# Conditioned attention and gated-MLP block with product-key expert retrieval

A Trainium2 kernel in raw Bass, and a series of changes to it. Each change is traced through the code, then its result is given.

The kernel runs attention and gated-MLP branches, then picks experts per token by product keys, with the five engine queues and the DMAs ordered by explicit semaphores. For the first 320 tokens the tensor engine builds gates from one-hot products in 80 groups of four tokens; the scalar engine copies them into `staged0`, `staged1` and `staged2`, and the sync queue stores those to `w_dram`. A loop over 128 expert blocks then loads raw weights and gate rows, splits the weights into high and low parts, multiplies, applies gelu and the gates, and multiplies again. The remaining 192 tokens use expert rows that the pool queue gathers into `u_rows` and `v_rows` and that the vector engine accumulates. Most buffers sit at fixed offsets in KB and reuse one another's bytes, so a buffer may be written only after a semaphore has shown that the earlier user of its bytes has ended.

## The inputs

The reference program's inputs, by name, type and shape:

~~~text
x: float32 [1, 512, 1024]
c: float32 [1, 1024]
ada_w: float32 [1, 1024, 6144]
ada_b: float32 [1, 6144]
pre_g1: float32 [1, 1024]
post_g1: float32 [1, 1024]
w_in: float32 [1, 1024, 4608]
gmlp_ln_g: float32 [1, 512]
gmlp_ln_b: float32 [1, 512]
gmlp_w_s: float32 [1, 8, 128, 128]
gmlp_b_s: float32 [1, 8, 128]
rel_bias: float32 [32, 8]
w_branch_attn: float32 [1, 512, 1024]
w_branch_gmlp: float32 [1, 512, 1024]
w_out: float32 [1, 1024, 1024]
pre_g2: float32 [1, 1024]
post_g2: float32 [1, 1024]
peer_w_query: float32 [1, 1024, 1024]
peer_sub_keys: float32 [1, 2, 128, 64]
peer_u: float32 [1, 16384, 1024]
peer_v: float32 [1, 16384, 1024]
~~~

## The kernel

This version passes the check below. Parts that the changes do not touch are left out, as marked.

~~~python
from contextlib import ExitStack
import math
import numpy as np
import concourse.bass as bass
from concourse import mybir
P = 128
D = 1024
S = 512
NT = S // P
KD = D // P
HALF = 512
H, DH = 8, 64
AW = H * DH
GW = D // 2
G, GD = 8, 64
BUCKETS, MAX_DIST = 32, 2048
PH, NK, QD = 8, 128, 128
TOPK = 16
EPS = 1e-6
NEG = -1e30
LOWEST = -3.0e38
F32 = mybir.dt.float32
F32R = mybir.dt.float32r
U32 = mybir.dt.uint32
ALU = mybir.AluOpType
ACT = mybir.ActivationFunctionType
AX = mybir.AxisListType.X
N_ADA, N_IN = 6 * D // HALF, (3 * AW + 2 * GW + 2 * D) // HALF
ADA_FIRST = 4
BLOCKS = [("in", b) for b in range(N_IN)] + [(kind, b) for kind in ("branch", "out") for b in range(2)]
BLOCK_NO = {block: n + ADA_FIRST - 1 for n, block in enumerate(BLOCKS)}
BLOCK_NO |= {("ada", b): b for b in range(ADA_FIRST - 1)}
RING = 3
GRP, XGRP = 4, 2
EXTRA = (1, 3)
PART = 3
ROWS = GRP + XGRP
DT = NT - 1
EX = P // 2
DS = DT * P - EX
STEP = 4
N_STEP = NK // STEP
CORNER = 4
CANDS = CORNER * TOPK + (TOPK - CORNER) * CORNER
EARLY = 32
OWN, SPLIT = NT - 1, NT - 2
POOL_ROWS = 2
SLICES = [(0, 8), (8, NK)]
def bucket_onehot():
    n = (S - 1) - np.arange(2 * S)
    exact = BUCKETS // 2
    nf = np.maximum(n, exact).astype(np.float32)
    large = exact + (np.log(nf / np.float32(exact)) / np.float32(math.log(MAX_DIST / exact))
                     * np.float32(BUCKETS - exact)).astype(np.int32)
    b = np.where(n < exact, n, np.minimum(large, BUCKETS - 1))
    hot = (np.arange(BUCKETS)[:, None] == b[None, :]) & (n >= 0)[None, :]
    return np.concatenate([hot, (n < 0)[None, :]]).astype(np.float32)
GATE_BLK = 5
def gate_jobs(a, b):
    return [("in", GATE_BLK + n // 4, n % 4) for n in range(a, b)]
# ... lines 61 to 67 left out
def gates_before(h):
    at = 4 + 2 * h if h < 4 else 8 + h
    return gate_jobs(at, at + 1)
def gates_behind(h):
    return gate_jobs(5 + 2 * h, 6 + 2 * h) if h < 4 else []
JOBS = {}
# ... lines 74 to 93 left out
BESIDE = [job for t in range(2, NT) for job in [("pq", t, f) for f in range(2)] + [("sc", t, q) for q in range(4)]] \
# ... lines 95 to 101 left out
NORMS = [(0, t) for t in range(NT)] + [(1, 0), (1, 1), (2, 0), (2, 1), (1, 2), (1, 3), (2, 2), (2, 3)]
NORM_NO = {norm: n + 1 for n, norm in enumerate(NORMS)}
def build(nc, x, c, ada_w, ada_b, rows_g, w_in, ln_gb, w_s, b_s, rel, w_branch, w_out, w_query, keys,
  u_exp, u_by_key, v_exp, hot, ident_in, anti_in, out):
    bias_dram = nc.dram_tensor("bias_scratch", [H, 2 * S], F32, kind="Internal").ap()
    ctx = ExitStack()
    with ctx:
        def sb(name, shape, dt=F32):
            return ctx.enter_context(nc.sbuf_tensor(name, shape, dt))
        def sem(name):
            return ctx.enter_context(nc.semaphore(name))
        base_byte = -(-nc.sbuf_base // 64) * 64
        def at(name, kb, shape, dt=F32):
            t = nc.alloc_sbuf_tensor_at(name, shape, dt, offset=base_byte + int(kb * 1024))
            return t[tuple(slice(None) for _ in shape)]
# ... lines 117 to 158 left out
        top_i = at("top_i", 172, [P, 2 * PH, TOPK], U32)
        best = at("best", 173, [P, PH, TOPK])
        shifted = at("shifted", 173.5, [P, 2, P])
        match = at("match", 28, [P, 4 * TOPK, TOPK])
        starts = at("starts", 102.5, [P, P])
        expd = [at(f"expd{e}", kb, [P, P]) for e, kb in enumerate((91.5, 103, 108.5, 109))]
        h2 = [at(f"h2_{t}", kb, [P, D]) for t, kb in enumerate((183.5, 187.5, 183.5))] + [h2_own]
        scores = at("scores", 191.5, [P, 2, PH, 2 * NK])
        early, late = (at(f"lists{e}", kb, [P, 1280]) for e, kb in enumerate((92, 103.5)))
        def places_of(t):
            m = early if t == 0 else late
            return (m[:, 0:384].bitcast(U32).rearrange("p (n h k) -> p n h k", n=3, h=PH),
                    m[:, 384:768].rearrange("p (n h k) -> p n (h k)", n=3, h=PH),
                    m[:, 768:1024].rearrange("p (a s) -> p a s", a=2),
                    m[:, 1024:1280].rearrange("p (n k) -> p n k", n=2 * PH))
        iota_f = small[:, 224:240]
        esum, einv = small[:, 240:248], small[:, 248:256]
        split_at = 183.5
        h2_hi = at("h2_hi", split_at, [P, KD, DS], F32R)
        h2_lo = at("h2_lo", split_at + 10, [P, KD, DS], F32R)
        picksT = at("picksT", 178.5, [P, 3, DS])
        h2x = at("h2x", 203.5, [P, D])
        idx_by = at("idx_by", 182.25, [P, NK // GRP, ROWS], U32)
        ex_picks = at("ex_picks", 183, [P, 2, EX])
        gate_by = at("gate_by", 175.5, [P, NK // GRP, ROWS])
        first_hot1 = [at(f"first_hot1_{r}", kb, [P, 4, P]) for r, kb in enumerate((109.5, 111.5))]
        first_hot2 = [at(f"first_hot2_{r}", kb, [P, 4, P]) for r, kb in enumerate((113.5, 115.5))]
        apart = at("apart", 117.5, [P, 4, P])
        hot1 = [at(f"hot1_{r}", kb, [P, 4, P]) for r, kb in enumerate((163.5, 165.5, 167.5, 169.5))]
        hot2 = [at(f"hot2_{r}", kb, [P, 4, P]) for r, kb in enumerate((24, 26, 171.5, 32))]
        lane_i = at("lane_i", 174.5, [P, P], mybir.dt.int32)
        lane = at("lane", 175, [P, P])
        staged = [at("staged0", 35.5, [P, NK, P]), at("staged1", 99.5, [P, NK, P]), at("staged2", 67.5, [P, NK, EX])]
        u_raw = at("u_raw", 35.5, [P, STEP, KD, P])
        v_raw = at("v_raw", 51.5, [P, STEP, D])
        w_row = at("w_row", 131.5, [P, STEP, DS])
        u_hi = at("u_hi", 137.5, [P, 2, KD, P], F32R)
        u_lo = at("u_lo", 145.5, [P, 2, KD, P], F32R)
        v_hi = at("v_hi", 153.5, [P, 2, D], F32R)
        v_lo = at("v_lo", 161.5, [P, 2, D], F32R)
        gel = at("gel", 169.5, [P, 2, DS])
        gated = at("gated", 172.5, [P, 2, DS])
        g_both = at("g_both", 177, [P, 2, DS, 2], F32R)
        u_rows = at("u_rows", 99.5, [P, ROWS, D])
        v_rows = at("v_rows", 67.5, [P, ROWS, D])
        acc_x = at("acc_x", 24, [P, D])
        fold = at("fold", 91.5, [P, 2, EX])
        y_out = at("y_out", 99.5, [P, DT, D])
        y_parts = at("y_parts", 111.5, [P, D])
        junk3 = at("junk3", 115.5, [P, D])
        tiny = small[:, 224:256]
        idx_u, idx_v = tiny[:, 0:ROWS].bitcast(U32), tiny[:, ROWS:2 * ROWS].bitcast(U32)
        dots, dots_gelu, coef = (tiny[:, n * ROWS:(n + 1) * ROWS] for n in (2, 3, 4))
        y_sq, y_rstd = tiny[:, 0:7], tiny[:, 7:11]
        def y_bank(t, f):
            return (banks[2 * t + f] if t < DT - 1 else banks[6 + f])[:, :]
        def mod(row):
            return gate2[:, :] if row == 5 else mods5[:, row, :]
        def cols(a, n=1):
            return small[:, a:a + n]
# ... lines 219 to 231 left out
        def prob(h, i):
            at = [0, 128, 384, 768][i]
            return probs[:, h % 2, at:at + P * (i + 1)]
        banks = [ctx.enter_context(nc.psum_tensor(f"bank{i}", [P, HALF], F32)) for i in range(8)]
        bank_full = [sem(f"bank_full{i}") for i in range(8)]
        bank_free = [sem(f"bank_free{i}") for i in range(8)]
        def bank(*job):
            return banks[PLACES[job][0]]
        def take(eng, *job):
            eng.wait_ge(bank_full[PLACES[job][0]], PLACES[job][1] + 1)
            return bank(*job)
        def free(*job):
            return bank_free[PLACES[job][0]]
        def last_of(jobs):
            return {PLACES[job][0]: PLACES[job][1] + 1 for job in sorted(jobs, key=JOBS.get)}
        def stored(eng, *jobs):
            for b, n in last_of(jobs).items():
                eng.wait_ge(bank_free[b], n)
        def multiplied(eng, *jobs):
            for b, n in last_of(jobs).items():
                eng.wait_ge(bank_full[b], n)
        def group(kind):
            return [j for j in JOBS if j[0] == kind]
        x_in = [sem(f"x_in{t}") for t in range(NT)]
# ... lines 256 to 292 left out
        w_dram = nc.dram_tensor("w_scratch", [P, NK, DS], F32, kind="Internal").ap()
        DS_GROUPS = P // 4
        ALL_GROUPS = DS // 4
        v_rows_by = v_exp.rearrange("(i b) d -> b i d", b=NK)
        def turn(j, q):
            return j // STEP + 1
        class Blocks:
            def __init__(self, array, axis):
                self.array, self.axis = array, axis
            def __getitem__(self, b):
                at_b = slice(b, b + 1) if isinstance(b, int) else bass.ds(b, 1)
                if self.axis == 0:
                    return self.array[at_b].rearrange("o p n -> (o p) n")
                return self.array[:, at_b].rearrange("p o n -> p (o n)")
        u_blocks, v_blocks, w_rows = Blocks(u_by_key, 0), Blocks(v_rows_by, 0), Blocks(w_dram, 1)
        def blk(n):
            return ring[:, n % RING]
# ... lines 310 to 318 left out
        def w_src(kind, b):
            return sources[kind][:, b * HALF:(b + 1) * HALF].rearrange("(k p) n -> p k n", p=P)
        def last_reader(kind, b):
            return {"ada": ("ada", b), "in": ("in", b, 3), "branch": ("bg", NT - 1, b), "out": ("y", NT - 1, b)}[kind]
        block = ctx.enter_context(nc.Block())
        @block.sync
        def _(sp):
            sp.dma_start(ccol, c).then_inc(c_in, 16)
            ring_blocks = [("ada", b) for b in range(ADA_FIRST - 1)] + BLOCKS
            def load(n):
                kind, b = ring_blocks[n]
                if n >= RING:
                    multiplied(sp, last_reader(*ring_blocks[n - RING]))
                sp.dma_start(blk(n), w_src(kind, b)).then_inc(blk_in[n % RING], 16)
# ... lines 333 to 374 left out
            for b in range(2):
                sp.dma_start(wq[:, b], w_query[:, b * HALF:(b + 1) * HALF].rearrange("(k p) n -> p k n", p=P))\
                    .then_inc(wq_in, 16)
            def load_experts(q, b):
                sp.dma_start(u_raw[:, q].rearrange("p k e -> p (k e)"), u_blocks[b]).then_inc(u_raw_in[q], 16)
                sp.dma_start(v_raw[:, q], v_blocks[b]).then_inc(v_raw_in[q], 16)
            def load_gates(q, b):
                sp.dma_start(w_row[:, q], w_rows[b]).then_inc(w_row_in[q], 16)
            def store_gates(t, lo, hi, signal):
                sp.wait_ge(w_staged, min(DS_GROUPS * (t + 1), ALL_GROUPS))
                n = min(P, DS - t * P)
                sp.dma_start(w_dram[:, lo:hi, t * P:t * P + n], staged[t][:, lo:hi, 0:n]).then_inc(signal, 16)
            sp.wait_ge(scores_read, NT)
            for half in range(2):
                sp.dma_start(h2x[half * EX:(half + 1) * EX], h2[SPLIT][EX:P]).then_inc(h2x_in, 16)
            sp.wait_ge(picks_ready, SPLIT + 1)
            sp.wait_ge(ex_ready, 1)
            for half in range(2):
                rows, cut = slice(half * EX, (half + 1) * EX), slice(half * EX, (half + 1) * EX)
                sp.dma_start(ex_picks[rows, 0], starts[EX:P, cut]).then_inc(ex_in, 16)
                sp.dma_start(ex_picks[rows, 1], picks[SPLIT][EX:P, 2, cut]).then_inc(ex_in, 16)
            store_gates(0, 0, NK, w_stored[0])
            sp.wait_ge(w_stored[0], 16)
            for q in range(STEP):
                load_experts(q, q)
            store_gates(1, 0, NK, w_stored[1])
            store_gates(2, *SLICES[0], w_slice[0])
            sp.wait_ge(w_stored[1], 16)
            sp.wait_ge(w_slice[0], 16)
            for q in range(STEP):
                load_gates(q, q)
            store_gates(2, *SLICES[1], w_slice[1])
            def refill(n, q):
                b = n * STEP + q
                sp.wait_ge(u_lo_done, b + 1)
                sp.wait_ge(v_lo_done, b + 1)
                sp.wait_ge(gated_done, b + 1)
                load_experts(q, b + STEP)
                load_gates(q, b + STEP)
            for q in range(STEP):
                refill(0, q)
            for q in range(1, len(SLICES)):
                sp.wait_ge(w_slice[q], 16)
            with sp.Fori(1, N_STEP - 1) as n:
                for q in range(STEP):
                    refill(n, q)
            sp.wait_ge(out_ready, 1)
            sp.dma_start(out[0, OWN * P:(OWN + 1) * P, :], acc0).then_inc(out_stored, 16)
            for t in range(DT):
                for f in range(2):
# ... lines 425 to 429 left out
        def _(pool):
            chain = [0]
            def link(ins):
                chain[0] += 1
                ins.then_inc(pool_chain, 1)
                pool.wait_ge(pool_chain, chain[0])
            def norm(k, t):
                pool.wait_ge(sq_ready, NORM_NO[k, t])
                link(pool.tensor_scalar(ms(k, t), sumsq(k, t), 1.0 / D, EPS, ALU.mult, ALU.add))
                pool.tensor_tensor(rstd(k, t), ms(k, t), mhalf, ALU.pow).then_inc(rstd_ready, 1)
# ... lines 440 to 461 left out
            for k, t in NORMS[NT:2 * NT]:
                norm(k, t)
            pool.memset(one, 1.0).then_inc(pool_const, 1)
            link(pool.iota(lane_i, pattern=[[1, P]], base=0, channel_multiplier=0))
            pool.tensor_copy(lane, lane_i).then_inc(pool_const, 1)
            for k, t in NORMS[2 * NT:3 * NT]:
                norm(k, t)
# ... lines 469 to 478 left out
            def gather_u(n, part):
                gather(n, part, u_exp, u_rows, idx_u, idx_u_set, u_rows_in)
            def gather_v(n, part):
                gather(n, part, v_exp, v_rows, idx_v, idx_v_set, v_rows_in)
            def gate_rows(n, g, to, token, some):
                slots = 2 if len(some) == 4 else 4
                if not isinstance(g, int) or g >= 2:
                    pool.wait_ge(w_full, g - (slots - 1))
                    pool.nop().then_inc(pool_passed, 1)
                if not isinstance(n, int) or n:
                    pool.wait_ge(hot2_pool, n)
                    pool.nop().then_inc(pool_passed, 1)
                four = slice(token, token + 4) if isinstance(token, int) else bass.ds(token, 4)
                pool.tensor_copy(four_picks, picksT[:, 1:3, four]).then_inc(picks_copied, 1)
                pool.wait_ge(picks_copied, n + 1)
                pool.nop().then_inc(pool_passed, 1)
# ... lines 495 to 501 left out
            for g in range(EARLY):
                gate_rows(g, g, first_hot2[g % 2], 4 * g, range(4))
            stored(pool, ("kT", 1), ("kT", 2))
            with pool.Fori(EARLY // 4, ALL_GROUPS // 4) as m:
                for n in range(2):
                    gate_rows(m * 2 + (EARLY // 2 + n), m * 4 + (2 * n + 1), hot2[2 * n + 1], m * 16 + (8 * n + 4),
                              range(4 - POOL_ROWS, 4))
            multiplied(pool, *group("h2T"))
            pool.wait_ge(idx_ready, 1)
            pool.wait_ge(w_stored[1], 16)
            for part in range(2):
                gather_u(0, part)
            pool.wait_ge(w_slice[0], 16)
            pool.wait_ge(w_slice[1], 16)
            for part in range(2):
                gather_v(0, part)
# ... lines 518 to 538 left out
        def _(pe):
            def start(*job):
                if PLACES[job][1]:
                    pe.wait_ge(free(*job), PLACES[job][1])
                return bank(*job)
            def full(last, *job):
                last.then_inc(bank_full[PLACES[job][0]], 1)
            def arrived(*block):
                return landed(pe, *block)
            def product(job, pairs):
                o = start(*job)
                for k, (a, b) in enumerate(pairs):
                    last = pe.matmul(o[:, :], a, b, start=(k == 0), stop=(k == len(pairs) - 1))
                full(last, *job)
            def transposes(job, blocks):
                o = start(*job)
                for k, a in enumerate(blocks):
                    last = pe.transpose(o[:, k * P:(k + 1) * P], a, ident[:, :])
                full(last, *job)
            pe.wait_ge(hot_in, 16)
            pe.wait_ge(rel_in, 16)
            for f in range(2):
                o = start("ext", f)
                full(pe.matmul(o[0:H, :], rel_sb, hot_sb[:, f * HALF:(f + 1) * HALF], start=True, stop=True),
                     "ext", f)
            pe.wait_ge(cond_ready, KD)
            for b in range(ADA_FIRST):
                w = arrived("ada", b)
# ... lines 567 to 573 left out
            def project(*jobs):
                for _, b, j in jobs:
                    w = arrived("in", b)
                    cut = slice(j * P, (j + 1) * P)
                    product(("in", b, j), [(w[:, k, cut], hT[:, k, :]) if b < 2 else (hT[:, k, cut], w[:, k, :])
                                           for k in range(KD)])
# ... lines 580 to 586 left out
            for n in range(2 * GATE_BLK):
                for job in in_and_ada(n):
                    if job[0] == "in":
                        project(job)
                    elif job[0] == "ada":
                        pe.wait_ge(cond_ready, KD + 1)
                        pe.wait_ge(chunks_summed, job[1] - ADA_FIRST + 1)
                        product(job, [(cond[:, 0, :], sums[:, job[1] % 2])])
# ... lines 595 to 640 left out
            def mixer_out(t):
                stored(pe, ("mT", t, 0), ("mT", t, 1))
                for f in range(2):
                    product(("y", t, f), [(mT[:, k, t * P:(t + 1) * P], wo[f][:, k, :]) for k in range(KD)])
# ... lines 645 to 648 left out
            def h2_across(t):
                pe.wait_ge(h2_ready, t + 1)
                for f in range(2):
                    transposes(("h2T", t, f), [h2[t][:, (4 * f + k) * P:(4 * f + k + 1) * P] for k in range(4)])
# ... lines 653 to 668 left out
            def picks_across(t):
                pe.wait_ge(picks_ready, t + 1)
                transposes(("kT", t), [picks[t][:, a, :] for a in range(3)])
# ... lines 672 to 681 left out
            stored(pe, *[j for j in JOBS if j not in BESIDE and JOBS[j] >= JOBS["h2T", 3, 1] - 7])
            def spread(g, place, ones, gates):
                if isinstance(g, int):
                    if g >= 2:
                        pe.wait_ge(w_staged, g - 1)
                else:
                    pe.wait_ge(w_staged, g - 1)
                for j in range(4):
                    last = pe.matmul(banks[6 + place % 2][:, j * P:(j + 1) * P], ones[:, j], gates[:, j],
                                     start=True, stop=True)
                last.then_inc(w_full, 1)
            for g in range(EARLY):
                pe.wait_ge(hot1_act, g + 1)
                pe.wait_ge(hot2_pool, g + 1)
                spread(g, g, first_hot1[g % 2], first_hot2[g % 2])
                t, n = 2 + g // (PH + 1), g % (PH + 1)
                if t < NT:
                    if n < PH:
                        query(t, n)
                    else:
                        match_keys(t)
            pe.wait_ge(w_staged, EARLY)
            picks_across(1)
            picks_across(2)
            stored(pe, ("kT", 1), ("kT", 2))
            with pe.Fori(EARLY // 4, ALL_GROUPS // 4) as m:
                for q in range(4):
                    pe.wait_ge(hots_dve, m * 4 + (q - (EARLY - 1)))
                    if q % 2 == 1:
                        pe.wait_ge(hot2_pool, m * 2 + (EARLY // 2 + q // 2 + 1))
                    spread(m * 4 + q, q, hot1[q], hot2[q])
            def first(j, r):
                pe.wait_ge(u_lo_done, j + 1)
                if not isinstance(j, int) or j >= 2:
                    pe.wait_ge(gel_done, j - 1)
                o = banks[6 + r][:, 0:DS]
                for k in range(KD):
                    pe.matmul(o, u_hi[:, r, k], h2_hi[:, k], start=(k == 0), stop=False)
                    pe.matmul(o, u_hi[:, r, k], h2_lo[:, k], start=False, stop=False)
                    last = pe.matmul(o, u_lo[:, r, k], h2_hi[:, k], start=False, stop=(k == KD - 1))
                last.then_inc(a_full, 1)
            def second(j, r):
# ... lines 724 to 742 left out
                if not is_last:
                    last.then_inc(v_done, 1)
            pe.wait_ge(w_staged, ALL_GROUPS)
            pe.wait_ge(h2_lo_done, 1)
            first(0, 0)
# ... lines 748 to 758 left out
            pe.wait_ge(fold_ready, 1)
            pe.wait_ge(gel_done, NK)
            pe.wait_ge(v_rows_used[1], N_STEP)
            for f in range(2):
                half = slice(f * HALF, (f + 1) * HALF)
                pe.matmul(banks[6 + f][EX:P, :], fold[:, 1], acc_x[:, half], start=True, stop=True)
                pe.wait_ge(parts_copied, f + 1)
                pe.matmul(banks[6 + f][0:EX, :], fold[:, 0], y_parts[:, half], start=True, stop=True).then_inc(folded, 1)
        @block.scalar
        def _(act):
            def quads(a, t, f):
                return a[:, 4 * f:4 * f + 4, t * P:(t + 1) * P]
            def four(o):
                return o[:, :].rearrange("p (k t) -> p k t", k=4)
            def squares(k, t, a, spare):
                if NT * k + t:
                    act.wait_ge(sq_ready, NT * k + t)
                act.activation(spare, a, ACT.Square, accum_out=sumsq(k, t)).then_inc(sq_ready, 1)
            act.wait_ge(c_in, 16)
            act.activation(ecol, ccol, ACT.Exp, scale=-1.0).then_inc(cond_exp, 1)
            for f in range(2):
                o = take(act, "ext", f)
                act.activation(ext[:, f * HALF:(f + 1) * HALF], o[0:H, :], ACT.Copy).then_inc(free("ext", f), 1)
            for t in range(NT):
                act.wait_ge(x_in[t], 16)
                squares(0, t, xr[:, t, :], junk)
            for t in range(NT):
                for f in range(2):
                    o = take(act, "hT", t, f)
                    act.activation(quads(hT, t, f), four(o), ACT.Copy).then_inc(free("hT", t, f), 1)
            act.wait_ge(sq_ready, NT)
            for b in range(GATE_BLK):
                if b == 1:
                    for h in range(H):
                        o = take(act, "bt", h)
                        act.activation(bias[:, h, :], o[:, :], ACT.Copy).then_inc(free("bt", h), 1)
                if b == 2:
                    continue
                for j in range(4):
                    o = take(act, "in", b, j)
                    done = free("in", b, j)
                    if b == 0:
                        act.activation(qT[:, j, :], o[:, :], ACT.Copy, scale=DH ** -0.5).then_inc(done, 1)
                    elif b == 1:
                        act.activation(kT[:, j, :], o[:, :], ACT.Copy).then_inc(done, 1)
                    else:
                        act.activation((zu, zv)[b - 3][:, j, :], o[:, :], ACT.Gelu_apprx_tanh).then_inc(done, 1)
# ... lines 806 to 811 left out
            def soft(h):
                for i in range(NT):
                    act.wait_ge(max_ready, NT * h + i + 1)
                    act.activation(prob(h, i), prob(h, i), ACT.Exp, bias=nmx(h, i), accum_out=rsum(h, i))\
                        .then_inc(exp_ready, 1)
# ... lines 817 to 820 left out
            for t in range(NT):
                o = take(act, "gT", t)
                act.activation(ygT[:, :, t * P:(t + 1) * P], four(o), ACT.Copy).then_inc(free("gT", t), 1)
            for h in range(H):
                if h + 1 < H:
# ... lines 826 to 837 left out
                o = take(act, "pv", h)
                act.activation(yaT[r0:r0 + DH, h // 2, :], o[r0:r0 + DH, :], ACT.Copy).then_inc(free("pv", h), 1)
            for t in range(NT):
                for f in range(2):
                    if (t, f) == (0, 0):
                        multiplied(act, ("pv", H - 1))
                    o = take(act, "mT", t, f)
                    act.activation(quads(mT, t, f), four(o), ACT.Copy, scale=0.5).then_inc(free("mT", t, f), 1)
            def mixer_out(t):
                for f in range(2):
                    o = take(act, "y", t, f)
                    act.activation(nat[:, t, f * HALF:(f + 1) * HALF], o[:, :], ACT.Copy)\
                        .then_inc(free("y", t, f), 1)
                stored(act, ("y", t, 0), ("y", t, 1))
            sq = [NT]
            def squares_of(k, t, a, spare):
                act.wait_ge(sq_ready, sq[0])
                act.activation(spare, a, ACT.Square, accum_out=sumsq(k, t)).then_inc(sq_ready, 1)
                sq[0] += 1
            def gates_exp(t):
                act.wait_ge(picked, t + 1)
                act.activation(expd[t], shifted[:, t % 2], ACT.Exp).then_inc(expd_ready, 1)
            def x_squares(t):
                act.wait_ge(x_new, t + 1)
                squares_of(2, t, xr[:, t, :], junk2)
# ... lines 863 to 870 left out
            def h2_across(t):
                for f in range(2):
                    o = take(act, "h2T", t, f)
                    act.activation(quads(h2T, t, f), four(o), ACT.Copy).then_inc(free("h2T", t, f), 1)
            def query(t, f):
                if t and f == 0:
                    multiplied(act, *[("sc", t - 1, q) for q in range(4)])
                o = take(act, "pq", t, f)
                act.activation(pqT[:, 4 * f:4 * f + 4, :], four(o), ACT.Copy).then_inc(free("pq", t, f), 1)
            def match_keys(t):
                if t >= 2:
                    act.wait_ge(scores_read, t - 1)
                else:
                    act.wait_ge(merge_read, 1)
                for q in range(4):
                    o = take(act, "sc", t, q)
                    act.activation(scores[:, t % 2, 2 * q:2 * q + 2, :], o[:, :].rearrange("p (e k) -> p e k", e=2),
                                   ACT.Copy).then_inc(free("sc", t, q), 1)
            def picks_across(t):
                o = take(act, "kT", t)
                n = min(P, DS - t * P)
                act.activation(picksT[:, :, t * P:t * P + n],
                               o[:, 0:3 * P].rearrange("p (a t) -> p a t", a=3)[:, :, 0:n], ACT.Copy)\
                    .then_inc(free("kT", t), 1)
            for t in range(2):
                h2_across(t)
# ... lines 897 to 906 left out
            h2_across(3)
            def stage(g, r, t, at_token):
                act.wait_ge(w_full, g + 1)
                o = banks[6 + r][:, :].rearrange("p (t b) -> p b t", t=4)
                tokens = slice(at_token, at_token + 4) if isinstance(at_token, int) else bass.ds(at_token, 4)
                act.activation(staged[t][:, :, tokens], o, ACT.Copy).then_inc(w_staged, 1)
            def stages(t, lo, hi):
                with act.Fori(lo, hi) as m:
                    for r in range(2):
                        stage(m * 2 + (t * DS_GROUPS + r), r, t, m * 8 + 4 * r)
            def first_hots(g):
                r = g % 2
                if g >= 2:
                    act.wait_ge(w_full, g - 1)
                if g >= 1:
                    act.wait_ge(hot1_act, g)
                for j in range(4):
                    at_t = slice(4 * g + j, 4 * g + j + 1)
                    ins = act.activation(apart[:, j], lane, ACT.Abs, bias=picksT[:, 0, at_t], scale=-1.0)
                ins.then_inc(apart_done, 1)
                act.wait_ge(apart_done, g + 1)
                act.activation(first_hot1[r], apart, ACT.Relu, bias=one, scale=-1.0).then_inc(hot1_act, 1)
            act.wait_ge(h2_ready, NT)
            act.wait_ge(sq_ready, sq[0])
            multiplied(act, *group("y"))
            act.wait_ge(pool_const, 2)
            stored(act, ("kT", 0))
            first_hots(0)
            first_hots(1)
            for g in range(EARLY):
                stage(g, g % 2, 0, 4 * g)
                if g + 2 < EARLY:
                    first_hots(g + 2)
                t, n = 2 + g // (PH + 1), g % (PH + 1)
                if t < NT and n in (3, 7):
                    query(t, n // 4)
                elif t < NT and n == PH:
                    match_keys(t)
                if g == 14:
                    gates_exp(1)
                if g == 26:
                    gates_exp(2)
            act.wait_ge(h2x_in, 32)
            act.activation(h2_hi, h2T[:, :, 0:DS], ACT.Copy).then_inc(h2_hi_done, 1)
            gates_exp(3)
            picks_across(1)
            picks_across(2)
            act.wait_ge(picks_ready, NT)
            act.wait_ge(h2_lo_done, 1)
            act.wait_ge(ex_in, 64)
            multiplied(act, ("kT", 1), *group("pq"))
            stages(1, 0, DS_GROUPS // 2)
            act.wait_ge(w_stored[0], 16)
            stages(2, 0, (ALL_GROUPS - 2 * DS_GROUPS) // 2)
            def u_high(j, q):
                r = q % 2
                act.wait_ge(u_raw_in[q], 16 * turn(j, q))
                if not isinstance(j, int) or j >= 2:
                    act.wait_ge(a_full, j - 1)
                act.activation(u_hi[:, r], u_raw[:, q], ACT.Copy).then_inc(u_hi_done, 1)
            def v_high(j, q):
                r = q % 2
                act.wait_ge(v_raw_in[q], 16 * turn(j, q))
                if not isinstance(j, int) or j >= 2:
                    act.wait_ge(v_done, j - 1)
                act.activation(v_hi[:, r], v_raw[:, q], ACT.Copy).then_inc(v_hi_done, 1)
            def block_step(b, q):
                r = q % 2
                act.wait_ge(a_full, b + 1)
                if not isinstance(b, int) or b >= 2:
                    act.wait_ge(gated_done, b - 1)
                act.activation(gel[:, r], banks[6 + r][:, 0:DS], ACT.Gelu_apprx_tanh).then_inc(gel_done, 1)
                if not isinstance(b, int) or b + 2 < NK:
                    u_high(b + 2, (q + 2) % STEP)
                act.wait_ge(gated_done, b + 1)
                if not isinstance(b, int) or b >= 2:
                    act.wait_ge(v_done, b - 1)
                act.activation(g_both[:, r, :, 0], gated[:, r], ACT.Copy).then_inc(g_hi_done, 1)
                if not isinstance(b, int) or b + 1 < NK:
                    v_high(b + 1, (q + 1) % STEP)
            def own_gelu(n):
                act.wait_ge(u_rows_used[1], n + 1)
                act.activation(dots_gelu, dots, ACT.Gelu_apprx_tanh).then_inc(own_gelu_done, 1)
            act.wait_ge(w_stored[1], 16)
            u_high(0, 0)
            u_high(1, 1)
            v_high(0, 0)
            for q in range(STEP):
                block_step(q, q)
                if q == 1:
                    own_gelu(0)
            with act.Fori(1, N_STEP - 1) as n:
                for q in range(STEP):
                    block_step(n * STEP + q, q)
                    if q == 1:
                        own_gelu(n)
            for q in range(STEP):
                block_step(NK - STEP + q, q)
                if q == 1:
                    own_gelu(N_STEP - 1)
            act.wait_ge(v_rows_used[1], N_STEP)
            act.wait_ge(sq_ready, sq[0])
            act.activation(junk3, acc0, ACT.Square, accum_out=y_sq[:, 2 * DT:2 * DT + 1]).then_inc(y_squared, 1)
            act.wait_ge(y_full, 1)
            for f in range(2):
# ... lines 1012 to 1023 left out
        def _(dve):
            chain = [0]
            def link(ins):
                chain[0] += 1
                ins.then_inc(dve_chain, 1)
                dve.wait_ge(dve_chain, chain[0])
# ... lines 1030 to 1033 left out
            for k in range(KD):
                dve.tensor_copy(cond[:, k, :], scol[:, k:k + 1].to_broadcast([P, P])).then_inc(cond_ready, 1)
            dve.wait_ge(ada_b_in, 16)
            def plus_bias(b):
                o = take(dve, "ada", b)
                half = mod(b // 2)[:, (b % 2) * HALF:(b % 2 + 1) * HALF]
                dve.tensor_tensor(half, o[:, :], half, ALU.add).then_inc(free("ada", b), 1)
            def with_gain(row, gain, one, by=ALU.add):
                link(dve.scalar_tensor_tensor(mod(row), mod(row), one, gain, by, ALU.mult))
            for b in range(ADA_FIRST):
# ... lines 1044 to 1112 left out
            def normed(h):
                for i in range(NT):
                    dve.wait_ge(exp_ready, NT * h + i + 1)
                    link(dve.reciprocal(rinv(h, i), rsum(h, i)))
                    dve.tensor_scalar(prob(h, i), prob(h, i), rinv(h, i), None, ALU.mult).then_inc(p_ready, 1)
# ... lines 1118 to 1136 left out
            def x_step(t):
                dve.wait_ge(rstd_ready, NORM_NO[1, t])
                dve.wait_ge(x_in[t], 32)
                link(dve.scalar_tensor_tensor(nat[:, t, :], nat[:, t, :], rstd(1, t), mod(2), ALU.mult, ALU.mult))
                dve.tensor_tensor(xr[:, t, :], xr[:, t, :], nat[:, t, :], ALU.add).then_inc(x_new, 1)
            def h2_step(t):
                rows = h2[t]
                dve.wait_ge(rstd_ready, NORM_NO[2, t])
                link(dve.scalar_tensor_tensor(rows, xr[:, t, :], rstd(2, t), mod(4), ALU.mult, ALU.mult))
                dve.tensor_tensor(rows, rows, mod(3), ALU.add).then_inc(h2_ready, 1)
            ticks = [0]
            def tick(ins):
                ticks[0] += 1
                ins.then_inc(dve_tick, 1)
            def settled():
                dve.wait_ge(dve_tick, ticks[0])
            def pick(t):
# ... lines 1154 to 1181 left out
                settled()
                dve.nop().then_inc(scores_read, 1)
                dve.tensor_copy(top_f, top_i)
                for h in range(PH):
# ... lines 1186 to 1238 left out
            def divide(t):
                dve.wait_ge(expd_ready, t + 1)
                heads = expd[t].rearrange("p (h k) -> p h k", h=PH)
                tick(dve.tensor_reduce(esum, heads, AX, ALU.add))
                settled()
                tick(dve.reciprocal(einv, esum))
                settled()
                dve.tensor_tensor(picks[t][:, 2, :].rearrange("p (h k) -> p h k", h=PH), heads,
                                  einv.unsqueeze(2).to_broadcast([P, PH, TOPK]), ALU.mult).then_inc(picks_ready, 1)
            x_step(0)
            x_step(1)
            h2_step(0)
            h2_step(1)
            multiplied(dve, *group("mT"))
            dve.wait_ge(h2_ready, 2)
            tick(dve.tensor_copy(iota_f, iota_i))
            pick(0)
            x_step(2)
            x_step(3)
            divide(0)
            multiplied(dve, ("h2T", 0, 0), ("h2T", 0, 1))
            h2_step(2)
            h2_step(3)
            pick(1)
            pick(2)
            divide(1)
            pick(3)
            divide(2)
            tick(dve.scalar_tensor_tensor(starts.bitcast(U32), picks[SPLIT][:, 0, :], float(NK), picks[SPLIT][:, 1, :],
                                          ALU.mult, ALU.add))
            settled()
            dve.nop().then_inc(ex_ready, 1)
            dve.wait_ge(h2_hi_done, 1)
            dve.tensor_tensor(h2_lo, h2T[:, :, 0:DS], h2_hi.bitcast(F32), ALU.subtract).then_inc(h2_lo_done, 1)
            divide(3)
            link(dve.memset(acc0, 0.0))
            dve.wait_ge(picks_ready, NT)
            by_four = [picks[OWN][:, a].rearrange("p (n s) -> p n s", s=GRP) for a in range(3)]
            mine = (slice(0, 3, 2), slice(0, 2)), (slice(4, 6), slice(2, 4))
            for to, of in mine:
                ins = dve.scalar_tensor_tensor(idx_by[:, :, to], by_four[0][:, :, of], float(NK), by_four[1][:, :, of],
                                               ALU.mult, ALU.add)
            tick(ins)
# ... lines 1282 to 1288 left out
            dve.tensor_copy(idx_by[:, :, 1:4:2], by_two[0].bitcast(U32)).then_inc(idx_ready, 1)
            stored(dve, ("kT", 1), ("kT", 2))
            dve.wait_ge(pool_const, 2)
            with dve.Fori(EARLY // 4, ALL_GROUPS // 4) as m:
                for r in range(4):
                    dve.wait_ge(w_full, m * 4 + (r - 3))
                    dve.tensor_tensor(hot1[r], lane.unsqueeze(1).to_broadcast([P, 4, P]),
                                      picksT[:, 0, bass.ds(m * 16 + 4 * r, 4)].unsqueeze(2).to_broadcast([P, 4, P]),
                                      ALU.is_equal)
                    for j in range(4 if r % 2 == 0 else 4 - POOL_ROWS):
                        token = bass.ds(m * 16 + (4 * r + j), 1)
                        ins = dve.tensor_scalar(hot2[r][:, j], lane, picksT[:, 1, token], picksT[:, 2, token],
                                                ALU.is_equal, ALU.mult)
                    ins.then_inc(hots_dve, 1)
            def u_low(j, q):
                r = q % 2
                dve.wait_ge(u_hi_done, j + 1)
                dve.tensor_tensor(u_lo[:, r], u_raw[:, q], u_hi[:, r].bitcast(F32), ALU.subtract)\
                    .then_inc(u_lo_done, 1)
            def v_low(j, q):
                r = q % 2
                dve.wait_ge(v_hi_done, j + 1)
                dve.tensor_tensor(v_lo[:, r], v_raw[:, q], v_hi[:, r].bitcast(F32), ALU.subtract)\
                    .then_inc(v_lo_done, 1)
            def block_step(b, q):
                r = q % 2
                dve.wait_ge(gel_done, b + 1)
                dve.wait_ge(w_row_in[q], 16 * turn(b, q))
                dve.tensor_tensor(gated[:, r], gel[:, r], w_row[:, q], ALU.mult).then_inc(gated_done, 1)
                if not isinstance(b, int) or b + 2 < NK:
                    u_low(b + 2, (q + 2) % STEP)
                dve.wait_ge(g_hi_done, b + 1)
                dve.tensor_tensor(g_both[:, r, :, 1], gated[:, r], g_both[:, r, :, 0].bitcast(F32), ALU.subtract)\
                    .then_inc(g_lo_done, 1)
            def next_values(b, q):
                if not isinstance(b, int) or b + 1 < NK:
                    v_low(b + 1, (q + 1) % STEP)
            def own(n, q):
# ... lines 1327 to 1346 left out
                for s in slots:
# ... lines 1348 to 1358 left out
                    elif s == 5:
                        dve.wait_ge(acc_tick, n * 4 + 4)
                    ins = dve.scalar_tensor_tensor(into, v_rows[:, s], coef[:, s:s + 1], into, ALU.mult, ALU.add)
                    ins.then_inc(v_rows_used[part] if s % PART == PART - 1 else acc_tick, 1)
            u_low(0, 0)
            u_low(1, 1)
            v_low(0, 0)
            dve.wait_ge(h2x_in, 32)
            dve.wait_ge(ex_placed, 2)
            dve.wait_ge(w_full, ALL_GROUPS)
            dve.memset(acc_x, 0.0).then_inc(ex_placed, 1)
            for q in range(STEP):
                block_step(q, q)
                own(0, q)
                next_values(q, q)
            dve.wait_ge(w_slice[len(SLICES) - 1], 16)
            two = ident.rearrange("p (t a) -> p t a", a=2)
            dve.tensor_tensor(fold[:, 0], two[:, :, 0], two[:, :, 1], ALU.add)
            dve.tensor_tensor(fold[:, 1], ident[:, 0:EX], ident[:, EX:P], ALU.add).then_inc(fold_ready, 1)
            with dve.Fori(1, N_STEP - 1) as n:
                for q in range(STEP):
# ... lines 1380 to 1389 left out
            link(dve.scalar_tensor_tensor(acc0, acc0, r, gate2, ALU.mult, ALU.mult))
            dve.tensor_tensor(acc0, xr[:, OWN, :], acc0, ALU.add).then_inc(out_ready, 1)
            for t in range(DT):
                r = y_rstd[:, t:t + 1]
# ... lines 1394 to 1400 left out
def kernel(x, c, ada_w, ada_b, pre_g1, post_g1, w_in, gmlp_ln_g, gmlp_ln_b, gmlp_w_s, gmlp_b_s, rel_bias,
# ... lines 1402 to 1423 left out
    args = [nc.dram_tensor(k, list(v.shape), F32, kind="ExternalInput").ap() for k, v in arrays.items()]
    out = nc.dram_tensor("out", [1, S, D], F32, kind="ExternalOutput").ap()
# ... lines 1426 to 1428 left out
~~~

## The check

Each version is built for the chip and then run in the instruction-level simulator with its race detector on. The run must end, and the outputs must be finite and agree with the reference within bounds. A version can fail by a data race (a PSUM bank conflict among them), a semaphore race, a deadlock, NaN or inf, wrong values, a read of memory that it has not written, or a refusal by the build. The simulator fills memory that was never written with NaN and refuses most reads of bytes that still belong to an earlier tile.

## Change 1, to the kernel above

~~~diff
--- before.py
+++ after.py
@@ -45,7 +45,7 @@
 EARLY = 32
 OWN, SPLIT = NT - 1, NT - 2
 POOL_ROWS = 2
-SLICES = [(0, 8), (8, NK)]
+SLICES = [(0, 8), (8, 64), (64, NK)]
 def bucket_onehot():
     n = (S - 1) - np.arange(2 * S)
     exact = BUCKETS // 2
@@ -189,8 +189,8 @@
         lane_i = at("lane_i", 174.5, [P, P], mybir.dt.int32)
         lane = at("lane", 175, [P, P])
         staged = [at("staged0", 35.5, [P, NK, P]), at("staged1", 99.5, [P, NK, P]), at("staged2", 67.5, [P, NK, EX])]
-        u_raw = at("u_raw", 35.5, [P, STEP, KD, P])
-        v_raw = at("v_raw", 51.5, [P, STEP, D])
+        u_raw = at("u_raw", 99.5, [P, STEP, KD, P])
+        v_raw = at("v_raw", 115.5, [P, STEP, D])
         w_row = at("w_row", 131.5, [P, STEP, DS])
         u_hi = at("u_hi", 137.5, [P, 2, KD, P], F32R)
         u_lo = at("u_lo", 145.5, [P, 2, KD, P], F32R)
@@ -199,10 +199,10 @@
         gel = at("gel", 169.5, [P, 2, DS])
         gated = at("gated", 172.5, [P, 2, DS])
         g_both = at("g_both", 177, [P, 2, DS, 2], F32R)
-        u_rows = at("u_rows", 99.5, [P, ROWS, D])
-        v_rows = at("v_rows", 67.5, [P, ROWS, D])
+        u_rows = at("u_rows", 35.5, [P, ROWS, D])
+        v_rows = at("v_rows", 59.5, [P, ROWS, D])
         acc_x = at("acc_x", 24, [P, D])
-        fold = at("fold", 91.5, [P, 2, EX])
+        fold = at("fold", 83.5, [P, 2, EX])
         y_out = at("y_out", 99.5, [P, DT, D])
         y_parts = at("y_parts", 111.5, [P, D])
         junk3 = at("junk3", 115.5, [P, D])
@@ -394,16 +394,15 @@
                 sp.dma_start(ex_picks[rows, 0], starts[EX:P, cut]).then_inc(ex_in, 16)
                 sp.dma_start(ex_picks[rows, 1], picks[SPLIT][EX:P, 2, cut]).then_inc(ex_in, 16)
             store_gates(0, 0, NK, w_stored[0])
-            sp.wait_ge(w_stored[0], 16)
-            for q in range(STEP):
-                load_experts(q, q)
             store_gates(1, 0, NK, w_stored[1])
             store_gates(2, *SLICES[0], w_slice[0])
             sp.wait_ge(w_stored[1], 16)
+            for q in range(STEP):
+                load_experts(q, q)
+            sp.wait_ge(w_stored[0], 16)
             sp.wait_ge(w_slice[0], 16)
             for q in range(STEP):
                 load_gates(q, q)
-            store_gates(2, *SLICES[1], w_slice[1])
             def refill(n, q):
                 b = n * STEP + q
                 sp.wait_ge(u_lo_done, b + 1)
@@ -412,6 +411,8 @@
                 load_experts(q, b + STEP)
                 load_gates(q, b + STEP)
             for q in range(STEP):
+                if q + 1 < len(SLICES):
+                    store_gates(2, *SLICES[q + 1], w_slice[q + 1])
                 refill(0, q)
             for q in range(1, len(SLICES)):
                 sp.wait_ge(w_slice[q], 16)
@@ -508,7 +509,7 @@
                               range(4 - POOL_ROWS, 4))
             multiplied(pool, *group("h2T"))
             pool.wait_ge(idx_ready, 1)
-            pool.wait_ge(w_stored[1], 16)
+            pool.wait_ge(w_stored[0], 16)
             for part in range(2):
                 gather_u(0, part)
             pool.wait_ge(w_slice[0], 16)
@@ -987,7 +988,6 @@
             def own_gelu(n):
                 act.wait_ge(u_rows_used[1], n + 1)
                 act.activation(dots_gelu, dots, ACT.Gelu_apprx_tanh).then_inc(own_gelu_done, 1)
-            act.wait_ge(w_stored[1], 16)
             u_high(0, 0)
             u_high(1, 1)
             v_high(0, 0)
~~~

The change exchanges the places of the raw expert blocks and the gathered rows, cuts staged2's store into three slices, reorders the sync queue's stores and loads, and alters the w_stored waits. Two things are to be checked: whether v_rows overlaps only bytes whose stores w_slice[0], w_slice[1] and w_stored[0] cover, and whether u_hi and v_hi are written only after staged1's store has ended.

In its new place `v_rows` takes 6 rows of 4 KB from 59.5 and ends at 83.5. `staged2` starts at 67.5 with 256 bytes a row, so slice (0, 8) ends at 69.5 and slice (8, 64) at 83.5. The remaining bytes belong to `staged0`, 35.5 to 99.5. Pool passes `pool.wait_ge(w_stored[0], 16)` before `gather_u` and the waits on `w_slice[0]` and `w_slice[1]` before `gather_v`, so every store that reads those bytes has ended. `fold`, at 83.5, lies on the third slice, and the vector engine first waits for `w_slice[len(SLICES) - 1]`.

`u_hi`, 137.5 to 145.5, and `v_hi`, 153.5 to 161.5, lie inside `staged1`, 99.5 to 163.5. The first `u_high` and `v_high` calls wait for `u_raw_in` or `v_raw_in` at 16, and the sync queue issues those loads only after `sp.wait_ge(w_stored[1], 16)`. Raw data that has landed therefore shows that the store has ended. `refill(0, q)` reads gate rows 4 to 7, all in slice 0, and both later slices are awaited ahead of row 8.

Verdict: it passes the check.

Result: the version passed the check.

## Change 2, to the kernel above

~~~diff
--- before.py
+++ after.py
@@ -987,7 +987,6 @@
             def own_gelu(n):
                 act.wait_ge(u_rows_used[1], n + 1)
                 act.activation(dots_gelu, dots, ACT.Gelu_apprx_tanh).then_inc(own_gelu_done, 1)
-            act.wait_ge(w_stored[1], 16)
             u_high(0, 0)
             u_high(1, 1)
             v_high(0, 0)
~~~

The change removes the scalar engine's wait on w_stored[1] ahead of its first u_high and v_high calls. Two things are to be checked: whether u_hi and v_hi, inside staged1's range, are still written only after the store of staged1 has finished reading, and whether u_lo and v_lo, written by the vector engine behind u_hi_done and v_hi_done, are ordered after that store too.

`staged1` spans 99.5 to 163.5. `u_hi[:, 0]` is 137.5 to 141.5, which is rows 76 to 83 of it, and `v_hi` is 153.5 to 161.5. The sync queue issues `load_experts(q, q)` after `sp.wait_ge(w_stored[0], 16)` and before `store_gates(1, 0, NK, w_stored[1])`. `u_high(0, 0)` waits only for `u_raw_in[0]` at 16, since `j` is 0. That count tells of the store of `staged0` and of the load, and not of a store issued behind the load. The last store wait on the scalar queue is now the one on `w_stored[0]` ahead of `stages(2, ...)`. The write of `u_hi` can land while the store still reads those rows.

`u_low(0, 0)` waits for `u_hi_done` at 1 and writes `u_lo` from 145.5. `v_low(0, 0)` waits for `v_hi_done` at 1 and writes from 161.5, where 2 KB still belong to `staged1`. Both inherit the missing order. `u_hi` is written ahead of them and races first; `w_dram` could take expert weights for gates.

Verdict: it fails with a data race.

Result: the version failed with a data race.

~~~text
RaceCondition: Single-core race (core 0)
WRITE(u_hi_136) without proper synchronization with prior op READ(staged1_131) that updates None to 16, but this WRITE only waited on None >= 0. The prior op is SDMA packets on HWDGE queue of SP (qSPDynamicHW) engines 0,1,2,3,4,5,6,7,8,9,10,11,12,13,14,15 (#61 on engine 0).
Prior Instruction I-256 :  SP DMACopy wait:S[w_staged]>=64 out=[dt.float32@w_scratch_set+128:[[320, 16384], [1, 1], [1, 128]]] in=[dt.float32@staged1_131_set:[[16384, 128], [128, 128], [1, 128]]] queue=qSPDynamicHW mode=Copy oob_is_err=True cce_op=AluOpType.bypass single_packet=False ant_dge_precooked=False  update:S[w_stored1]+=16
[cut]
~~~

## Change 3, on top of change 1

~~~diff
--- before.py
+++ after.py
@@ -509,7 +509,7 @@
                               range(4 - POOL_ROWS, 4))
             multiplied(pool, *group("h2T"))
             pool.wait_ge(idx_ready, 1)
-            pool.wait_ge(w_stored[0], 16)
+            pool.wait_ge(w_stored[1], 16)
             for part in range(2):
                 gather_u(0, part)
             pool.wait_ge(w_slice[0], 16)
~~~

The change makes the pool queue wait on w_stored[1] instead of w_stored[0] before its first gather_u calls. Two things are to be checked: whether some chain of waits on the pool queue puts the gather into u_rows after the store that reads staged0, and whether gather_v into v_rows follows every store that reads its bytes, staged0's included.

`u_rows`, 35.5 to 59.5, lies in `staged0`. Ahead of the gathers the pool queue runs `gate_rows` up to `m = 19`, `n = 1`, where `g` is 79 and `some` has two entries. `slots` is then 4, and `pool.wait_ge(w_full, g - (slots - 1))` asks for 76. The 76th increment is `spread` of group 75, which stands behind `pe.wait_ge(w_staged, g - 1)`, a wait for 74. Increments of `w_staged` from 65 on come from `stages(2, ...)`, which the scalar engine enters only after `act.wait_ge(w_stored[0], 16)`. So the store of `staged0` has ended before `gather_u`, though no printed pool line names its semaphore.

`v_rows`, 59.5 to 83.5, covers bytes of `staged0` and rows 0 to 64 of `staged2`, the slices (0, 8) and (8, 64). `gather_v` waits for both at 16, and their stores wait for `w_staged` at 80, again beyond the scalar engine's wait. The new wait can be met: `store_gates(1, 0, NK, w_stored[1])` needs 64 staged groups, and the pool work that feeds them is all ahead of it.

Verdict: it passes the check.

Result: the version passed the check.

## Change 4, to the kernel above

~~~diff
--- before.py
+++ after.py
@@ -508,7 +508,7 @@
                               range(4 - POOL_ROWS, 4))
             multiplied(pool, *group("h2T"))
             pool.wait_ge(idx_ready, 1)
-            pool.wait_ge(w_stored[1], 16)
+            pool.wait_ge(w_stored[0], 16)
             for part in range(2):
                 gather_u(0, part)
             pool.wait_ge(w_slice[0], 16)
~~~

The change makes the pool queue wait on w_stored[0] instead of w_stored[1] before its first gather_u calls. Two things are to be checked: whether the gather into u_rows, at 99.5, is ordered after the store that reads staged1, and whether gather_v into v_rows, behind w_slice[0] and w_slice[1], follows every store that reads the bytes of staged0 and staged2 there.

`u_rows` takes 24 KB from 99.5 and ends at 123.5, inside `staged1`, 99.5 to 163.5. The sync queue issues `store_gates(1, 0, NK, w_stored[1])` behind its own `sp.wait_ge(w_stored[0], 16)` and the four `load_experts` calls, so `w_stored[0]` reaches 16 before that store is even issued. The pool queue's other waits add little: the last `gate_rows` asks `w_full` for 76, hence 74 staged groups, which shows that `staged1` is filled and not that it has been read. `multiplied(pool, *group("h2T"))` counts earlier tensor work, and `idx_ready` counts index arithmetic of the vector engine. The gather runs on the pool's own DMA queue, where only a waited semaphore would order it behind a sync-queue store. It can overwrite gates that the store is still reading.

`v_rows`, 67.5 to 91.5, covers rows 0 to 96 of `staged2`, inside the slices (0, 8) and (8, 128), both awaited; its `staged0` bytes are covered by the new wait itself. That place holds, and the race lies at `u_rows`.

Verdict: it fails with a data race.

Result: the version failed with a data race.

~~~text
RaceCondition: Single-core race (core 0)
WRITE(u_rows_143) without proper synchronization with prior op READ(staged1_131) that updates w_stored1 to 16, but this WRITE only waited on w_stored1 >= 0. Both are SDMA packets (numbered per (queue, engine) ring, over the whole run, in the order their producers registered them): prior is packets on HWDGE queue of SP (qSPDynamicHW) engines 0,1,2,3,4,5,6,7,8,9,10,11,12,13,14,15 (#61 on engine 0); current is packets on SWDGE queue 0 (qPoolDynamic) engines 0,1,2,3,4,5,6,7,8,9,10,11,12,13,14,15 (#5 on engine 0): different DMA queues, and nothing but a waited semaphore orders packets across queues [cut]
[cut]
~~~

## Change 5, on top of change 1

~~~diff
--- before.py
+++ after.py
@@ -45,6 +45,7 @@
 EARLY = 32
 OWN, SPLIT = NT - 1, NT - 2
 POOL_ROWS = 2
+ACT_PLACE = 2
 SLICES = [(0, 8), (8, 64), (64, NK)]
 def bucket_onehot():
     n = (S - 1) - np.arange(2 * S)
@@ -183,7 +184,7 @@
         gate_by = at("gate_by", 175.5, [P, NK // GRP, ROWS])
         first_hot1 = [at(f"first_hot1_{r}", kb, [P, 4, P]) for r, kb in enumerate((109.5, 111.5))]
         first_hot2 = [at(f"first_hot2_{r}", kb, [P, 4, P]) for r, kb in enumerate((113.5, 115.5))]
-        apart = at("apart", 117.5, [P, 4, P])
+        apart, late_apart = (at(f"apart{n}", kb, [P, 4, P]) for n, kb in enumerate((117.5, 28)))
         hot1 = [at(f"hot1_{r}", kb, [P, 4, P]) for r, kb in enumerate((163.5, 165.5, 167.5, 169.5))]
         hot2 = [at(f"hot2_{r}", kb, [P, 4, P]) for r, kb in enumerate((24, 26, 171.5, 32))]
         lane_i = at("lane_i", 174.5, [P, P], mybir.dt.int32)
@@ -708,6 +709,8 @@
             with pe.Fori(EARLY // 4, ALL_GROUPS // 4) as m:
                 for q in range(4):
                     pe.wait_ge(hots_dve, m * 4 + (q - (EARLY - 1)))
+                    if q == ACT_PLACE:
+                        pe.wait_ge(hot1_act, m + (EARLY + 1 - EARLY // 4))
                     if q % 2 == 1:
                         pe.wait_ge(hot2_pool, m * 2 + (EARLY // 2 + q // 2 + 1))
                     spread(m * 4 + q, q, hot1[q], hot2[q])
@@ -911,10 +914,21 @@
                 o = banks[6 + r][:, :].rearrange("p (t b) -> p b t", t=4)
                 tokens = slice(at_token, at_token + 4) if isinstance(at_token, int) else bass.ds(at_token, 4)
                 act.activation(staged[t][:, :, tokens], o, ACT.Copy).then_inc(w_staged, 1)
-            def stages(t, lo, hi):
-                with act.Fori(lo, hi) as m:
-                    for r in range(2):
-                        stage(m * 2 + (t * DS_GROUPS + r), r, t, m * 8 + 4 * r)
+            def late_hots(m):
+                act.wait_ge(w_full, m * 4 + (ACT_PLACE - 3))
+                act.wait_ge(hot1_act, m + (EARLY - EARLY // 4))
+                for j in range(4):
+                    token = m * 16 + (4 * ACT_PLACE + j)
+                    at_t = slice(token, token + 1) if isinstance(m, int) else bass.ds(token, 1)
+                    ins = act.activation(late_apart[:, j], lane, ACT.Abs, bias=picksT[:, 0, at_t], scale=-1.0)
+                ins.then_inc(apart_done, 1)
+                act.wait_ge(apart_done, m + (EARLY + 1 - EARLY // 4))
+                act.activation(hot1[ACT_PLACE], late_apart, ACT.Relu, bias=one, scale=-1.0).then_inc(hot1_act, 1)
+            def four_stages(t, m, more):
+                for r in range(4):
+                    stage(m * 4 + r, r % 2, t, m * 16 + (4 * r - t * P))
+                    if r == ACT_PLACE and more:
+                        late_hots(m + 1)
             def first_hots(g):
                 r = g % 2
                 if g >= 2:
@@ -956,9 +970,13 @@
             act.wait_ge(h2_lo_done, 1)
             act.wait_ge(ex_in, 64)
             multiplied(act, ("kT", 1), *group("pq"))
-            stages(1, 0, DS_GROUPS // 2)
+            late_hots(EARLY // 4)
+            with act.Fori(EARLY // 4, 2 * DS_GROUPS // 4) as m:
+                four_stages(1, m, True)
             act.wait_ge(w_stored[0], 16)
-            stages(2, 0, (ALL_GROUPS - 2 * DS_GROUPS) // 2)
+            with act.Fori(2 * DS_GROUPS // 4, ALL_GROUPS // 4 - 1) as m:
+                four_stages(2, m, True)
+            four_stages(2, ALL_GROUPS // 4 - 1, False)
             def u_high(j, q):
                 r = q % 2
                 act.wait_ge(u_raw_in[q], 16 * turn(j, q))
@@ -1271,7 +1289,6 @@
             dve.wait_ge(h2_hi_done, 1)
             dve.tensor_tensor(h2_lo, h2T[:, :, 0:DS], h2_hi.bitcast(F32), ALU.subtract).then_inc(h2_lo_done, 1)
             divide(3)
-            link(dve.memset(acc0, 0.0))
             dve.wait_ge(picks_ready, NT)
             by_four = [picks[OWN][:, a].rearrange("p (n s) -> p n s", s=GRP) for a in range(3)]
             mine = (slice(0, 3, 2), slice(0, 2)), (slice(4, 6), slice(2, 4))
@@ -1292,9 +1309,10 @@
             with dve.Fori(EARLY // 4, ALL_GROUPS // 4) as m:
                 for r in range(4):
                     dve.wait_ge(w_full, m * 4 + (r - 3))
-                    dve.tensor_tensor(hot1[r], lane.unsqueeze(1).to_broadcast([P, 4, P]),
-                                      picksT[:, 0, bass.ds(m * 16 + 4 * r, 4)].unsqueeze(2).to_broadcast([P, 4, P]),
-                                      ALU.is_equal)
+                    if r != ACT_PLACE:
+                        dve.tensor_tensor(hot1[r], lane.unsqueeze(1).to_broadcast([P, 4, P]),
+                                          picksT[:, 0, bass.ds(m * 16 + 4 * r, 4)].unsqueeze(2)
+                                          .to_broadcast([P, 4, P]), ALU.is_equal)
                     for j in range(4 if r % 2 == 0 else 4 - POOL_ROWS):
                         token = bass.ds(m * 16 + (4 * r + j), 1)
                         ins = dve.tensor_scalar(hot2[r][:, j], lane, picksT[:, 1, token], picksT[:, 2, token],
@@ -1366,6 +1384,7 @@
             dve.wait_ge(h2x_in, 32)
             dve.wait_ge(ex_placed, 2)
             dve.wait_ge(w_full, ALL_GROUPS)
+            link(dve.memset(acc0, 0.0))
             dve.memset(acc_x, 0.0).then_inc(ex_placed, 1)
             for q in range(STEP):
                 block_step(q, q)
~~~

The change moves the late hot1[2] one-hots from the vector engine to the scalar engine, through a new late_apart buffer, regroups the staging loops by four, and clears acc0 later. Two things are to be checked: whether late_hots reads picksT only after the scalar engine's own picks_across writes have completed, and whether late_apart's bytes at 28 are clear of match and acc0 throughout its use.

`late_hots(EARLY // 4)` has `m = 8`, so it reads `picksT[:, 0, at_t]` for tokens 136 to 139. `picks_across(1)` writes columns 128 to 255 on the same engine, and its completion adds to `free("kT", 1)`. Behind it the scalar queue waits for `picks_ready`, `h2_lo_done` and `ex_in`; `multiplied(act, ("kT", 1), *group("pq"))` counts `bank_full`, the tensor engine's product and not the copy. `late_hots` itself waits for `w_full` at 31 and `hot1_act` at 32, both reached by early groups. No wait counts the copy's completion. The Trainium skill's page "VectorE: DVE Perf Modes" records a ScalarE accumulator output read stale by the next instruction, so queue order is no substitute. The read is unordered against the write.

`late_apart` is 28 to 30. All `pick` calls stand ahead of `divide(3)`, the fourth `picks_ready`, which the scalar engine awaits. The clearing of `acc0` follows `w_full` at 80; group 78 needed `hot1_act` at 44, raised by `late_hots(19)`. That place adds no fault.

Verdict: it fails with a data race.

Result: the version failed with a data race.

~~~text
RaceCondition: Single-core race (core 0)
READ(picksT_110) without proper synchronization with prior op WRITE(picksT_110) which is Activation instruction #386, but this READ is only synchronized with Activation instructions through #385.
Prior Instruction I-4115 : ACT Activation wait:S[bank_full0]>=28 out=[dt.float32@picksT_110_set+128:[[960, 128], [320, 3], [1, 128]]] in=[dt.float32@bank0_set:[[512, 128], [1, 384]], 0, 1, 0] func=ActivationFunctionType.Copy  update:S[bank_free0]++1
Current Instruction I-4127 : ACT Activation wait:S[hot1_act]>=32 out=[dt.float32@apart1_120_set:[[512, 128], [1, 128]]] in=[dt.float32@lane_130_set:[[128, 128], [1, 128]], dt.float32@picksT_110_set+136:[[960, 128], [1, 1]], -1, 0] func=ActivationFunctionType.Abs 
~~~
